# A change to a kernel

A Trainium2 kernel in Tile. Each change is traced through the code before it is run; then its result is given, and at the end why.

## The inputs

From the reference program:

~~~python
D_MODEL = 1024
BATCH = 1
SEQ = 256
DEPTH = 2
GRID_W = 64
CTX_LEN = 256
EPS = 1e-6
ROPE_THETA = 10000.0
Q_BLOCK = 128
FOURIER_WIDTH = D_MODEL // 4
FOURIER_GROUPS = 4
FOURIER_GROUP_DIM = FOURIER_WIDTH // FOURIER_GROUPS
DIFF_WIDTH = D_MODEL - FOURIER_WIDTH
DIFF_HEAD_DIM = 64
DIFF_V_DIM = 2 * DIFF_HEAD_DIM
DIFF_HEADS = DIFF_WIDTH // DIFF_V_DIM
IN_WIDTH_EVEN = 3 * DIFF_WIDTH + FOURIER_WIDTH
ATTN_SCALE = DIFF_HEAD_DIM ** -0.5
LAMBDA_STD = 0.1
CONV_WIDTH = 31
D_FF = -(-8 * D_MODEL // (3 * 256)) * 256
N_A_LAYERS = DEPTH // 2
N_B_LAYERS = DEPTH - N_A_LAYERS
D_RNN = D_MODEL
RG_HEADS = 4
RG_BLOCK = D_RNN // RG_HEADS
CONV_W = 4
RG_C = 8.0
HEAD_DIM = 128
N_HEADS = D_MODEL // HEAD_DIM
D_ATT = N_HEADS * HEAD_DIM
MOBA_BLOCK = 256
MOBA_TOPK = 3
Q_CHUNK = 16
NEG_INF = -1e30
_drawn_inputs = setup_inputs
def setup_inputs(seed=0):
    out = dict(first_inputs(seed))
    for name, value in second_inputs(seed + 1).items():
        if name != "x":
            out[name + "_2"] = value
    return out
def setup_inputs(seed=0):
    import zlib
    import numpy as np
    out = dict(_drawn_inputs(seed))
    spreads = {}
    factors = {'ev_lambda_q2': 8.0,
     'od_pw1_b': 8.0,
     'od_dw_b': 6.042,
     'od_ln_g': 3.55,
     'od_ln_b': 7.726,
     'od_pw2_b': 5.187,
     'norm_g_2': 5.685,
     'rg_conv_b_2': 7.574,
     'rg_b_a_2': 8.0,
     'rg_b_x_2': 8.0,
     'kv_norm_g_2': 8.0,
     'kv_mod_b_2': 8.0,
     'final_norm_g_2': 2.795}
    for name, (base, spread) in spreads.items():
        noise = np.random.default_rng([zlib.crc32(name.encode()), seed]).standard_normal(out[name].shape)
        drawn = base * np.exp(spread * noise) if base else spread * noise
        out[name] = jnp.asarray(drawn.astype(out[name].dtype))
    for name, factor in factors.items():
        out[name] = (out[name] * factor).astype(out[name].dtype)
    return out
~~~

## The kernel

This version passes the check below. Parts that the changes do not touch are left out, as marked.

~~~python
import math
from contextlib import ExitStack, contextmanager
import numpy as np
import concourse.bacc as bacc
import concourse.bass as bass
import concourse.tile as tile
from concourse import mybir
from concourse.bass_utils import run_bass_kernel_spmd
F32 = mybir.dt.float32
F32R = mybir.dt.float32r
AF = mybir.ActivationFunctionType
OP = mybir.AluOpType
AX = mybir.AxisListType
D = 1024
KT = 8
S = 256
FF = 2816
NF = FF // 256
EPS = 1e-6
HD = 6
TAPS = 31
HALO = TAPS // 2
NEG = -1e30
COLS = {}
def _layout():
    off = 0
    for name, n in [
        ("c", 8), ("c_ctx", 8), ("c_2", 8), ("mod_b", 160),
        ("mix_g0", 8), ("mix_g1", 8), ("ffn_g0", 8), ("ffn_g1", 8), ("norm_g20", 8), ("norm_g21", 8),
        ("subln_g", 1), ("lam", 4), ("pw1_b", 16), ("dw_b", 8), ("ln_g", 8), ("ln_b", 8), ("pw2_b", 8),
        ("final_g", 8), ("rg_conv_w", 32), ("rg_conv_b", 8), ("rg_b_a", 8), ("rg_b_x", 8),
        ("rg_lambda", 8), ("kv_norm_g", 8), ("final_norm_g_2", 8), ("dw_w", 256),
    ]:
        COLS[name] = (off, n)
        off += n
    return off
NCOLS = _layout()
def _constants():
# ... lines 39 to 51 left out
    quad = np.tile(np.eye(32, dtype=np.float32), (4, 1))
    ca = np.concatenate([ident, ones, sel, mask, quad], axis=1)
    t = np.arange(S, dtype=np.float64)
    ang = 2.0 * np.pi * (np.outer(t, t) % S) / S
    ct = np.cos(ang).astype(np.float32).reshape(2, 128, S).transpose(1, 0, 2).reshape(128, 2 * S)
    st = np.sin(ang).astype(np.float32).reshape(2, 128, S).transpose(1, 0, 2).reshape(128, 2 * S)
    c = np.arange(64, dtype=np.float64)
    angc = 2.0 * np.pi * (np.outer(c, c) % 64) / 64
    cc = np.zeros((128, 128), np.float32)
    sc = np.zeros((128, 128), np.float32)
    for b in range(2):
        cc[64 * b:64 * b + 64, 64 * b:64 * b + 64] = np.cos(angc) / 128.0
        sc[64 * b:64 * b + 64, 64 * b:64 * b + 64] = -np.sin(angc) / 128.0
    inv = (np.float32(10000.0) ** (-np.arange(0, 32, 2, dtype=np.float32) / np.float32(32))).astype(np.float32)
    row = np.repeat(np.arange(S // 64, dtype=np.float32), 64)
    col = np.tile(np.arange(64, dtype=np.float32), S // 64)
    a32 = np.concatenate([row[:, None] * inv, col[:, None] * inv], axis=-1).astype(np.float32)
    cos = np.tile(np.cos(a32).T, (4, 1)).astype(np.float32)
    sin = np.tile(np.sin(a32).T, (4, 1)).astype(np.float32)
    one_col = np.zeros((128, 64), np.float32)
    one_col[:, 32] = 1.0
    cb = np.concatenate([perm, cos, sin, ct, st, cc, sc, one_col], axis=1)
    return np.ascontiguousarray(ca), np.ascontiguousarray(cb)
CB_OFF = {"perm": (0, 128), "cos": (128, 256), "sin": (384, 256), "ct": (640, 512), "st": (1152, 512),
          "cc": (1664, 128), "sc": (1792, 128), "one_col": (1920, 64)}
NCB = 1984
SEG = {n: i for i, n in enumerate((
    "a0.sh1", "a0.sc1", "a0.g1", "a0.sh2", "a0.sc2", "a0.g2", "a1.sh1", "a1.sc1", "a1.g1", "a1.sh2", "a1.sc2",
    "a1.g2", "m0.sh", "m0.sc", "m0.g", "m1.sh", "m1.sc", "m1.g", "kv.sh", "kv.sc"))}
MV_ORDER = [("pe", "a0.sc1"), ("pe", "a0.sh1"), ("dve", "a0.g1"), ("dve", "a0.sh2"), ("dve", "a0.sc2"),
            ("pe", "a1.sh2"), ("dve", "a0.g2"), ("dve", "a1.sh1"), ("dve", "a1.sc1"), ("dve", "a1.g1"),
            ("pe", "a1.sc2"), ("dve", "m0.sh"), ("pe", "a1.g2"), ("pe", "m0.sc"),
            ("dve", "kv.sh"), ("dve", "kv.sc"), ("dve", "m1.sh"), ("dve", "m1.sc"), ("pe", "m0.g"), ("pe", "m1.g")]
class Weights:
    RAW = 3
    def __init__(self, rawp, hlp, load, split):
        self.rawp, self.load_, self.split_ = rawp, load, split
        self.slots = [("h", hlp)] * 5
        self.chunks, self.raws, self.halves, self.held = [], {}, {}, []
        self.loaded = self.done = self.used = 0
    def add(self, kind, src):
        self.chunks.append((kind, src))
    def load(self, n=1):
        while n and self.loaded < min(len(self.chunks), self.done // 2 + self.RAW):
            raw = self.rawp.tile([128, 2048], F32, name="raw", tag="raw")
            self.load_(raw, self.chunks[self.loaded][1])
            self.raws[self.loaded] = raw
            self.loaded += 1
            n -= 1
    def ahead(self, n=9):
        while n and self.slots and self.done < 2 * self.loaded:
            c, j = divmod(self.done, 2)
            kind = self.chunks[c][0]
            raw = self.raws[c]
            a = 8 if kind != "rows" else 4
            if kind == "cols":
                v = raw.rearrange("p (k m) -> p k m", k=8)[:, :, 128 * j:128 * j + 128]
            else:
                v = raw[:, 1024 * j:1024 * j + 1024].rearrange("p (k m) -> p k m", k=a)
            slot = self.slots.pop(0)
            hi, lo = [slot[1].tile([128, a, 1024 // a], F32R, name=slot[0] + t, tag=slot[0] + t) for t in ("hi", "lo")]
            self.split_(v, hi, lo)
            self.halves[self.done] = (hi, lo, slot)
            self.done += 1
            n -= 1
            if j:
                del self.raws[c]
            self.load(self.RAW)
    def get(self, n=1):
        self.slots += self.held
        self.load(self.RAW)
        self.ahead()
        out = [self.halves.pop(self.used + i) for i in range(n)]
        self.held = [x[2] for x in out]
        self.used += n
        return [x[:2] for x in out]
def body(ctx, tc, A):
    nc = tc.nc
    V, ACT, G, SP, PE = nc.vector, nc.scalar, nc.gpsimd, nc.sync, nc.tensor
    ET = mybir.EngineType
    ctx.enter_context(tc.manual_schedule(engines={ET.PE, ET.SP}))
    consts = ctx.enter_context(tc.tile_pool(name="consts", bufs=1))
    rawp = ctx.enter_context(tc.tile_pool(name="rawp", bufs=3))
    hlp = ctx.enter_context(tc.tile_pool(name="hlp", bufs=5))
    mvp = ctx.enter_context(tc.tile_pool(name="mvp", bufs=3))
    wk = ctx.enter_context(tc.tile_pool(name="wk", bufs=2))
    psm = ctx.enter_context(tc.tile_pool(name="psm", bufs=3, space=bass.MemoryType.PSUM))
    psa = ctx.enter_context(tc.tile_pool(name="psa", bufs=4, space=bass.MemoryType.PSUM))
    psv = ctx.enter_context(tc.tile_pool(name="psv", bufs=1, space=bass.MemoryType.PSUM))
    cols = consts.tile([128, NCOLS], F32, name="cols")
    SP.dma_start(cols, A["cols"])
    ca = consts.tile([128, 424], F32, name="ca")
    G.dma_start(ca, A["ca"])
    xT = consts.tile([128, KT, S], F32, name="xT")
    SP.dma_start(xT, A["xT"])
    def col(name, i=0, n=1):
        o = COLS[name][0] + i
        return cols[:, o:o + n]
    def cview(name):
        o, n = COLS[name]
        return cols[:, o:o + n]
    ident = ca[:, 0:128]
    ones = ca[:, 128:256]
    sel = ca[:, 256:264]
    mask = ca[:, 264:392]
    quad = ca[:, 392:424]
    eps = consts.tile([128, 1], F32, name="eps")
    V.memset(eps, EPS)
    onesd = consts.tile([128, 128], F32, name="onesd")
    V.memset(onesd, 1.0 / D)
    def mm_tile():
        return psm.tile([128, 512], F32, name="mm", tag="mm")
    def acc_tile():
        return psa.tile([128, 512], F32, name="acc", tag="acc")
    def tmp(name="t", w=256, pool=None, bufs=2):
        return (pool or wk).tile([128, w], F32, name=name, tag=f"{name}{w}", bufs=bufs)
    sc = consts.tile([128, 24], F32, name="sc")
    ACT.activation(sc, cols[:, 0:24], AF.Silu)
    st0 = consts.tile([128, KT, 32], F32, name="st0")
    V.tensor_copy(st0[:, :, 0:16], sc[:, 0:8, None].to_broadcast([128, 8, 16]))
    V.tensor_copy(st0[:, :, 16:32], sc[:, 8:16, None].to_broadcast([128, 8, 16]))
    mods = consts.tile([128, len(SEG), 8], F32, name="mods")
    modc = consts.tile([128, 2, 8], F32, name="modc")
    class mv:
        chunks = [(kind, SEG[s], q) for kind, s in MV_ORDER for q in range(4)]
        loaded = used = op = 0
        free = [("mvp", mvp)] * 3
        tiles = {}
        acc = None
        accp = None
        todo = []
        lag = 0
        ready = set()
    def mv_load(n=9):
        while n and mv.free and mv.loaded < len(mv.chunks):
            kind, s, q = mv.chunks[mv.loaded]
            if kind == "dve" and mv.loaded >= mv.used + 2:
                return
            name, pool = mv.free.pop(0)
            w = pool.tile([128, 2, 1024], F32, name=name, tag=name)
            for kk in range(2) if s < 2 and q == 3 else ():
                SP.dma_start(w[:, kk], A["mvw"][s, q, :, kk])
            if s >= 2 or q < 3:
                SP.dma_start(w, A["mvw"][s, q])
            mv.tiles[mv.loaded] = (w, (name, pool))
            mv.loaded += 1
            n -= 1
    def mv_next(kind):
        k, s, q = mv.chunks[mv.used]
        assert k == kind, (k, kind, s)
        if mv.used not in mv.tiles:
            mv_load(1)
        return mv.tiles[mv.used][0], s, q
    def mv_done():
        mv.free.append(mv.tiles.pop(mv.used)[1])
        mv.used += 1
        mv_load()
    def mv_finish(s, ps):
        row = wk.tile([128, 256], F32, name="mvrow", tag="mvrow", bufs=1)
        def out():
            pc = mm_tile()
            for j in range(2):
                PE.matmul(pc[:, 8 * j:8 * j + 8], row[:, 128 * j:128 * j + 128], sel, start=True, stop=True)
            v = pc[:, 0:16].rearrange("p (j g) -> p g j", j=2)
            mb = cview("mod_b").rearrange("p (s g j) -> p s g j", s=len(SEG), g=4)[:, s]
            V.tensor_tensor(out=mods[:, s].rearrange("p (g j) -> p g j", g=4), in0=v[:, 0:4], in1=mb, op=OP.add)
            if s < 2:
                V.tensor_tensor(out=modc[:, s].rearrange("p (g j) -> p g j", g=4), in0=v[:, 4:8], in1=mb, op=OP.add)
            mv.ready.add(s)
        with later():
            ACT.activation(row, ps, AF.Copy)
        mv.todo.insert(0, out)
    def tick():
        if mv.todo:
            mv.todo.pop(0)()
    def flush():
        while mv.todo:
            tick()
    def mod(name):
        if SEG[name] not in mv.ready:
            flush()
        assert SEG[name] in mv.ready, name
        return mods[:, SEG[name]]
    def pump(n):
        for _ in range(n):
            w, s, q = mv_next("pe")
            if q == 0:
                flush()
                mv.ps = psv.tile([128, 256], F32, name="mvps", tag="mvps")
            o = 0 if s < 12 else 16
            for kk in range(2):
                k = 2 * q + kk
                st = st0[:, k] if s < 2 else sc[:, o + k:o + k + 1].to_broadcast([128, 32])
                for g in range(4):
                    PE.matmul(mv.ps[32 * g:32 * g + 32], st, w[:, kk, 256 * g:256 * g + 256],
                              start=(k == 0), stop=(k == KT - 1), skip_group_check=True, tile_position=(0, 32 * g))
            mv_done()
            if q == 3:
                ps = mv.ps
                mv.todo.append(lambda: mv_finish(s, ps))
    def dve_tick(n):
        for _ in range(n):
            if mv.used >= len(mv.chunks) or mv.chunks[mv.used][0] != "dve":
                return
            w, s, q = mv_next("dve")
            kk, half = divmod(mv.op, 2)
            k = 2 * q + kk
            o = 0 if s < 12 else 16
            c = sc[:, o + k:o + k + 1]
            cs = slice(512 * half, 512 * half + 512)
            if k == 0 and half == 0:
                flush()
                mv.acc = mv.accp()
            with later():
                if k == 0:
                    V.tensor_scalar(mv.acc[:, cs], w[:, kk, cs], c, None, op0=OP.mult)
                else:
                    V.scalar_tensor_tensor(out=mv.acc[:, cs], in0=w[:, kk, cs], scalar=c, in1=mv.acc[:, cs],
                                           op0=OP.mult, op1=OP.add)
            mv.op = (mv.op + 1) % 4
            if mv.op == 0:
                mv_done()
                if q == 3:
                    def sums(acc=mv.acc, s=s):
                        ps = psv.tile([128, 256], F32, name="mvps", tag="mvps")
                        for g in range(4):
                            PE.matmul(ps[32 * g:32 * g + 32], ones[:, 0:32], acc[:, 256 * g:256 * g + 256],
                                      start=True, stop=True, skip_group_check=True, tile_position=(0, 32 * g))
                        mv_finish(s, ps)
                    mv.todo += [lambda: None] * mv.lag + [sums]
    crit = []
    @contextmanager
    def later():
        with ExitStack() as st:
            for i in crit:
                st.enter_context(tc.issue_after(i))
            yield
    def gain(name, scale, g):
        t = consts.tile([128, KT], F32, name=name)
        V.scalar_tensor_tensor(out=t, in0=scale, scalar=1.0, in1=g, op0=OP.add, op1=OP.mult)
        return t
    def load(raw, src):
        SP.dma_start(raw.rearrange("p (a b) -> p a b", a=src.shape[1]), src if len(src.shape) == 3 else
                     src.rearrange("p a b -> p (a b)"))
    def split(raw, hi, lo):
        with later():
            ACT.activation(hi, raw, AF.Copy)
            V.tensor_tensor(out=lo, in0=raw, in1=hi, op=OP.subtract)
    W = Weights(rawp, hlp, load, split)
    for c in (3, 4, 5, 0, 1, 2):
# ... lines 302 to 306 left out
    def add_ffn(l):
        for f in range(NF + 1):
            if f < NF:
                W.add("cols", A[f"w13_{l}"][2 * f])
                W.add("cols", A[f"w13_{l}"][2 * f + 1])
            if f:
                W.add("down", A[f"w2_{l}"][f - 1])
# ... lines 314 to 335 left out
    def mm3k(ps, whl, xhl, k, kx, first, last, xs=None):
        hi, lo = whl
        xh, xl = xhl[:2]
        rh = xh[:, kx] if xs is None else xh[:, kx, xs]
        rl = xl[:, kx] if xs is None else xl[:, kx, xs]
        PE.matmul(ps, hi[:, k], rh, start=first, stop=False, skip_group_check=True)
        PE.matmul(ps, hi[:, k], rl, start=False, stop=False, skip_group_check=True)
        PE.matmul(ps, lo[:, k], rh, start=False, stop=last, skip_group_check=True)
    def mm3(pss, whls, xhl, ks=range(KT), xs=None, bank=1, before=None):
        n = len(ks)
        for i, k in enumerate(ks):
            if before:
                before(k)
            for b, (ps, whl) in enumerate(zip(pss, whls)):
                mm3k(ps, whl, xhl, k, k, i == 0 and b % bank == 0, i == n - 1, xs)
    def hilo(hi, lo, t, bias=None):
        if bias is None:
            a = ACT.activation(hi, t, AF.Copy)
            b = V.tensor_tensor(out=lo, in0=t, in1=hi, op=OP.subtract)
        else:
            a = ACT.activation(hi, t, AF.Identity, bias=bias)
            b = V.scalar_tensor_tensor(out=lo, in0=t, scalar=bias, in1=hi, op0=OP.add, op1=OP.subtract)
        return [a.ins, b.ins]
    def project(nblocks, hl, evac, first=2, hook=None, ks=range(KT), before=None, n=0):
# ... lines 360 to 371 left out
    class Sums:
        def __init__(self, n=1, dve=0, weights=None, to=None):
            self.ps = mm_tile()
            self.n, self.pend, self.count, self.at, self.dve, self.acc = n, [], 0, 0, dve, None
            self.w, self.to = weights, to
        def add(self, *ts):
            if self.count < self.dve:
                if self.acc is None:
                    self.acc = ts
                else:
                    to = self.acc if self.to is None else self.to
                    for o, a, t in zip(to, self.acc, ts):
                        V.tensor_tensor(out=o, in0=a, in1=t, op=OP.add)
                    self.acc = to
                if self.count == self.dve - 1:
                    self.pend.append(self.acc)
            else:
                self.pend.append(ts)
            self.count += 1
        def square(self, x):
            sq = tmp("sa", bufs=2) if self.count == 0 and self.dve else tmp("sq", bufs=4)
            ACT.activation(sq, x, AF.Square)
            self.add(sq)
        def pe(self):
            last = KT - max(self.dve - 1, 0) - 1
            for ts in self.pend:
                for i, t in enumerate(ts):
                    for j in range(2):
                        o = self.ps[:, 2 * i + j:2 * i + j + 1] if self.w is None else self.ps[:, j:j + 3:2]
                        r = onesd[:, 0:1] if self.w is None else self.w[:, self.at]
                        PE.matmul(o, t[:, 128 * j:128 * j + 128], r,
                                  start=(self.at == 0 and i + j == 0), stop=(self.at == last), skip_group_check=True)
                self.at += 1
            self.pend = []
    def spread(v, room=acc_tile):
        n = v.shape[1]
        dg = wk.tile([128, 4, 128], F32, name="dg", tag="dg", bufs=1)[:, 0:n]
        for j in range(n):
            V.tensor_scalar(dg[:, j], ident, v[:, j:j + 1], None, op0=OP.mult)
        ps = room()[:, 0:128 * n]
        PE.matmul(ps, ones, dg.rearrange("p a b -> p (a b)"), start=True, stop=True)
        return ps
    def small(n=2):
        return wk.tile([128, n], F32, name="sm", tag=f"sm{n}", bufs=4)
    dum = consts.tile([128, 1], F32, name="dum")
    def preload(func):
        ACT.activation(dum, eps, func)
    def inverse(sums):
        r = small()
        ACT.activation(r, sums.ps[:, 0:2], AF.Sqrt, bias=eps)
        V.reciprocal(r, r)
        return r
    def rstd(sums, fillers=0):
        sums.pe()
        pump(fillers)
        return spread(inverse(sums))
    hn = []
    def htile():
        pool = hn[0]
        hn.reverse()
        hh = pool.tile([128, KT, S + 2], F32R, name="hhi", tag="hhi")
        hl = pool.tile([128, KT, S + 2], F32R, name="hlo", tag="hlo")
        return hh[:, :, 0:S], hl[:, :, 0:S], hh, hl
    def modulated(x, rb, gn, sh, hl, ks=range(KT)):
        hi, lo = hl[:2]
        for k in ks:
            t = tmp("ht")
            V.scalar_tensor_tensor(out=t, in0=x[:, k], scalar=gn[:, k:k + 1], in1=rb, op0=OP.mult, op1=OP.mult)
            last = hilo(hi[:, k], lo[:, k], t, bias=sh[:, k:k + 1])
        return last
    class Raw:
        def __init__(self, g, sh, hl=None):
            self.g, self.sh = g, sh
            self.hl = hl or htile()[2:]
            hi, lo = self.hl
            v = sh[:, :, None].to_broadcast([128, KT, 2])
            ACT.activation(hi[:, :, S:], v, AF.Copy)
            V.tensor_tensor(out=lo[:, :, S:], in0=v, in1=hi[:, :, S:], op=OP.subtract)
        def add(self, n):
            hi, lo = self.hl
            g = self.g[:, n:n + 1]
            ACT.activation(hi[:, n, 0:S], xT[:, n], AF.Identity, scale=g)
            V.scalar_tensor_tensor(out=lo[:, n, 0:S], in0=xT[:, n], scalar=g, in1=hi[:, n, 0:S],
                                   op0=OP.mult, op1=OP.subtract)
        def products(self, sums, chain=inverse):
            ws = W.get(4)
            crit.clear()
            pss = [acc_tile()[:, 0:S + 2] for _ in range(4)]
            def before(k):
                if k == 2:
                    sums.pe()
                    self.r = chain(sums)
                if k == 4:
                    self.rb = spread(self.r, mm_tile)
            mm3(pss, ws, self.hl, before=before)
            return pss
        def normed(self):
            h = htile()
            crit[:] = modulated(xT, self.rb, self.g, self.sh, h)
            self.rs = tmp("sa", bufs=2)
            with later():
                ACT.activation(self.rs, self.rb, AF.Copy)
            return h
        def settle(self, ps):
            t, b = tmp("sq", bufs=4), small(1)
            V.tensor_copy(b, ps[:, S:S + 1])
            V.tensor_tensor(out=t, in0=ps[:, 0:S], in1=self.rs, op=OP.mult)
            return t, b
    def residual(ps, n, gate):
        V.scalar_tensor_tensor(out=xT[:, n], in0=ps, scalar=gate[:, n:n + 1], in1=xT[:, n],
                               op0=OP.mult, op1=OP.add)
    def residual_project(hl, gate, raw=None, ks=range(KT), before=None):
        sums = Sums(1, KT)
        def evac(n, ps):
            residual(ps, n, gate)
            sums.square(xT[:, n])
            if raw:
                raw.add(n)
        preload(AF.Sqrt)
        project(KT, hl, evac, 4, None, ks, before)
        return sums
    def ffn(fp, raw, pss, gate, cols2, hook, following):
        hl = raw.normed()
        acc = []
        sums = nxt = None
        def down(f, ghl):
            nonlocal sums, nxt
            w2 = W.get(2)
            last = f == NF - 1
            order = [(j, n) for j in range(2) for n in range(KT)]
            if last:
                g = mod(gate)
                nxt = following()
                sums = Sums(1, 6) if cols2 is None else Sums(1, 0, cols2)
                order = [(j, n) for m in range(4) for n in (2 * m, 2 * m + 1) for j in range(2)]
            if not acc:
                acc.extend(acc_tile().rearrange("p (a b) -> p a b", a=2) for _ in range(4))
            for i, (j, n) in enumerate(order):
                hi, lo = w2[j]
                o = acc[n // 2][:, n % 2]
                first = f == 0 and j == 0
                fin = last and j == 1
                gh, gl = ghl[0][:, j], ghl[1][:, j]
                PE.matmul(o, hi[:, n], gh, start=(first and n % 2 == 0), stop=False, skip_group_check=True)
                PE.matmul(o, hi[:, n], gl, start=False, stop=False, skip_group_check=True)
                PE.matmul(o, lo[:, n], gh, start=False, stop=fin, skip_group_check=True)
                if last and i % 4 == 3:
                    sums.pe()
                    for n in (i // 2 - 1, i // 2):
                        residual(acc[n // 2][:, n % 2], n, g)
                        sums.square(xT[:, n])
                        nxt.add(n)
        prev = None
        for f in range(NF):
            gh = fp.tile([128, 2, 256], F32R, name="gh", tag="gh", bufs=2)
            gl = fp.tile([128, 2, 256], F32R, name="gl", tag="gl", bufs=2)
            def evac(j, ps):
                s = tmp("fs")
                ACT.activation(s, ps[:, 0:256], AF.Silu)
                g = tmp("fg")
                V.tensor_tensor(out=g, in0=s, in1=ps[:, 256:512], op=OP.mult)
                hilo(gh[:, j], gl[:, j], g)
            if f == 0:
                for j in range(2):
                    t, b = raw.settle(pss[2 * j])
                    s = tmp("fs")
                    ACT.activation(s, t, AF.Silu, bias=b)
# ... lines 539 to 556 left out
            if f == NF - 1:
                preload(AF.Sqrt)
            if prev is not None:
                down(*prev)
                hook()
# ... lines 562 to 564 left out
    with ExitStack() as p1:
        l0 = p1.enter_context(tc.tile_pool(name="l0", bufs=1, reuse_waits="tile"))
        ksb = l0.tile([128, HD * 512], F32, name="ksb", tag="ksb").rearrange("p (a b) -> p a b", a=HD)
        qz = l0.tile([128, HD * 512], F32, name="qz", tag="qz").rearrange("p (a c b) -> p a c b", a=HD, c=2)
        fsb = l0.tile([128, 2, 256], F32, name="fsb")
        fw = l0.tile([128, 2, 128], F32, name="fw")
        vsb = l0.tile([128, 3072], F32, name="vsb", tag="vsb").rearrange("p (a b) -> p a b", a=4)
        cb = l0.tile([128, KT * (S + 2)], F32, name="cb", tag="cb")
        def cbv(name):
            o, n = CB_OFF[name]
            return cb[:, o:o + n]
# ... lines 576 to 593 left out
        with ExitStack() as p0:
            cxp = p0.enter_context(tc.tile_pool(name="cxp", bufs=1, reuse_waits="tile"))
            hh = cxp.tile([128, KT, 512], F32R, name="h0hi")
            hl_ = cxp.tile([128, KT, 512], F32R, name="h0lo")
# ... lines 598 to 608 left out
            lp = l0.tile([128, 2], F32, name="lp")
# ... lines 610 to 612 left out
            le = l0.tile([128, 2], F32, name="le")
            ACT.activation(le, pl[:, 0:2], AF.Exp)
            lam = l0.tile([128, 1], F32, name="lam")
            V.scalar_tensor_tensor(out=lam, in0=le[:, 0:1], scalar=0.2, in1=le[:, 1:2], op0=OP.add, op1=OP.subtract)
            e = consts.tile([128, 8], F32, name="e")
            z = consts.tile([128, 8], F32, name="z")
            z2 = consts.tile([128, 8], F32, name="z2")
            pz = consts.tile([128, 8], F32, name="pz")
            sp4 = consts.tile([128, 8], F32, name="sp4")
            nsp4 = consts.tile([128, 8], F32, name="nsp4")
            sp2 = consts.tile([128, 8], F32, name="sp2")
# ... lines 624 to 639 left out
            hb = consts.tile([128, 2, 8], F32, name="hb")
# ... lines 641 to 652 left out
            vacc = cxp.tile([128, 1024], F32, name="vacc")
            mv.accp = lambda: vacc
            def rope(src, outs):
                pr = mm_tile()[:, 0:256]
                PE.matmul(pr, cbv("perm"), src, start=True, stop=True)
                t1 = tmp("rp1", pool=cxp)
                V.tensor_tensor(out=t1, in0=src, in1=cbv("cos"), op=OP.mult)
                t2 = tmp("rp2", pool=cxp, bufs=1)
                V.tensor_tensor(out=t2, in0=pr, in1=cbv("sin"), op=OP.mult)
                for (p0_, p1_, o) in outs:
                    V.tensor_tensor(out=o, in0=t1[p0_:p1_], in1=t2[p0_:p1_], op=OP.add)
            pend = []
            def ropes():
                while pend:
                    rope(*pend.pop(0))
            pk = [mm_tile(), mm_tile()]
            mm3(pk, W.get(2), (hh, hl_))
            crit.clear()
            for h in range(HD):
# ... lines 672 to 679 left out
                ACT.activation(kr, ps[:, 256:512], AF.Copy)
                pend.append((kr, [(0, 128, ksb[:, h, 256:512])]))
                tick()
                dve_tick(3 if h else 0)
            for h in range(HD):
# ... lines 685 to 688 left out
                ACT.activation(kr, ps, AF.Copy)
                pend.append((kr, [(0, 64, qz[0:64, h, 0]), (64, 128, qz[64:128, h, 1])]))
                tick()
                dve_tick(2)
            def rows(ws, tb, hh, hl_):
                ps = mm_tile()[:, 0:256]
                ts = slice(128 * tb, 128 * tb + 128)
                for k in range(KT):
                    hi, lo = ws[k // 4]
                    PE.matmul(ps, hh[:, k, ts], hi[:, k % 4], start=(k == 0), stop=False)
                    PE.matmul(ps, hh[:, k, ts], lo[:, k % 4], start=False, stop=False)
                    PE.matmul(ps, hl_[:, k, ts], hi[:, k % 4], start=False, stop=(k == KT - 1))
                return ps
            for c in range(4):
                ws = W.get(2)
                for tb in (range(4) if c < 3 else range(2, 4)):
# ... lines 705 to 711 left out
                    dve_tick(2)
            while mv.chunks[mv.used][0] == "dve":
                dve_tick(1)
            flush()
        with ExitStack() as p2:
            at = p2.enter_context(tc.tile_pool(name="at", bufs=2, reuse_waits="tile"))
            osb = at.tile([128, HD, 256], F32, name="osb", tag="osb", bufs=1)
            pss = psv.tile([128, 256], F32, name="mvps", tag="mvps")[0:32]
            sg = at.tile([128, 1], F32, name="sg", tag="sg", bufs=1)
# ... lines 721 to 723 left out
            def scores(i):
                h, qb = divmod(i, 2)
                p = at.tile([128, 2, 512], F32, name="p", tag="p")
                s = at.tile([128, 8], F32, name="s", tag="s", bufs=4)
                for c in range(2):
                    sp_ = acc_tile()
                    PE.matmul(sp_, qz[:, h, c, 128 * qb:128 * qb + 128], ksb[:, h], start=True, stop=True)
                    V.tensor_reduce(out=s[:, c:c + 1], in_=sp_, axis=AX.X, op=OP.max)
                    V.tensor_scalar(s[:, 2 + c:3 + c], s[:, c:c + 1], -0.125, None, op0=OP.mult)
                    ACT.activation(p[:, c], sp_, AF.Exp, bias=s[:, 2 + c:3 + c], scale=0.125,
                                   accum_out=s[:, 4 + c:5 + c])
                half[i] = (p, s)
            def combine(i):
                p, s = half[i]
                V.reciprocal(s[:, 6:8], s[:, 4:6])
                V.tensor_scalar(s[:, 7:8], s[:, 7:8], lam, None, op0=OP.mult)
                V.tensor_scalar(p[:, 1], p[:, 1], s[:, 7:8], None, op0=OP.mult)
                V.scalar_tensor_tensor(out=p[:, 0], in0=p[:, 0], scalar=s[:, 6:7], in1=p[:, 1],
                                       op0=OP.mult, op1=OP.subtract)
            def turn(i):
                h, qb = divmod(i, 2)
                p, _ = half.pop(i)
                if qb == 0:
                    aTs[h] = at.tile([128, 4, 256], F32, name="aT", tag="aT")
                pt = mm_tile()
                for kb in range(4):
                    PE.transpose(pt[:, 128 * kb:128 * kb + 128], p[:, 0, 128 * kb:128 * kb + 128], ident)
                ACT.activation(aTs[h][:, :, 128 * qb:128 * qb + 128], pt.rearrange("p (a b) -> p a b", a=4), AF.Copy)
            sqs = {}
            def values(h):
                aT = aTs.pop(h)
                po = mm_tile()[:, 0:256]
                for kb in range(4):
                    PE.matmul(po, vsb[:, kb, 128 * h:128 * h + 128], aT[:, kb], start=(kb == 0), stop=(kb == 3))
                ACT.activation(osb[:, h], po, AF.Copy)
                sqs[h] = tmp("sq", bufs=4)
                ACT.activation(sqs[h], osb[:, h], AF.Square)
            def squares(h):
                PE.matmul(pss, cbv("one_col")[:, 32 - h:64 - h], sqs.pop(h), start=(h == 0), stop=(h == HD - 1),
                          skip_group_check=True)
            ct = cbv("ct").rearrange("p (a b) -> p a b", a=2)
            stt = cbv("st").rearrange("p (a b) -> p a b", a=2)
            pqs, pzs = [], []
            def times(cbk):
# ... lines 768 to 773 left out
                if cbk == 0:
                    t = at.tile([128, 512], F32, name="pqs", tag="pqs", bufs=1)
                else:
                    t = wk.tile([128, 4, 128], F32, name="dg", tag="dg", bufs=1).rearrange("p a b -> p (a b)")
                ACT.activation(t, pq, AF.Copy)
                pqs.append(t)
            def channels(cbk):
                pz = mm_tile()[:, 0:256]
                PE.matmul(pz, cbv("cc"), pqs[cbk][:, 0:256], start=True, stop=False)
                PE.matmul(pz, cbv("sc"), pqs[cbk][:, 256:512], start=False, stop=True)
                zs = tmp("fs")
                ACT.activation(zs, pz, AF.Copy)
                pzs.append(zs)
            def groups(cbk):
                pf = mm_tile()[:, 0:256]
                PE.matmul(pf, fw[:, cbk], pzs[cbk], start=True, stop=True)
                t = tmp("fg")
                ACT.activation(t, pf, AF.Copy)
                hilo(oh[:, HD + cbk], ol[:, HD + cbk], t)
            def subln(h):
                pb = mm_tile()[:, 0:256]
                PE.matmul(pb, ident[0:32, h:h + 1].to_broadcast([32, 128]), rr[0:32], start=True, stop=True)
                t = tmp("ht")
                V.scalar_tensor_tensor(out=t, in0=osb[:, h], scalar=sg, in1=pb, op0=OP.mult, op1=OP.mult)
                hilo(oh[:, h], ol[:, h], t)
            NH = 2 * HD
# ... lines 800 to 814 left out
            oh = l0.tile([128, HD * 512], F32R, name="oh", tag="ksb")[:, 0:KT * S]
            ol = l0.tile([128, HD * 512], F32R, name="ol", tag="qz")[:, 0:KT * S]
# ... lines 817 to 823 left out
            rt = at.tile([128, 256], F32, name="rt", tag="rt", bufs=1)
            ACT.activation(rt[0:32], pss, AF.Sqrt, bias=eps[0:32], scale=1.0 / 128)
            rr = at.tile([128, 256], F32, name="rr", tag="rr", bufs=1)
            V.reciprocal(rr[0:32], rt[0:32])
            rh = l0.tile([128, 3072], F32R, name="rh", tag="vsb")[:, 0:KT * (S + 2)]
            rl = l0.tile([128, KT * (S + 2)], F32R, name="rl", tag="cb")
# ... lines 830 to 834 left out
    hn += [ctx.enter_context(tc.tile_pool(name=f"hn{i}", bufs=1, reuse_waits="tile")) for i in range(2)]
    mvx = ctx.enter_context(tc.tile_pool(name="mvx", bufs=1, reuse_waits="tile"))
    mv.free.append(("mvx", mvx))
    W.slots.append(("x", mvx))
    mv_load()
    with tc.tile_pool(name="f0", bufs=1, reuse_waits="tile") as fp:
        mv.accp = lambda: fp.tile([128, 1024], F32, name="vacc", tag="vacc")
        raw, sums = ffn(fp, raw, pss, "a0.g2", None, lambda: dve_tick(2),
                        lambda: Raw(gain("g1", mod("a1.sc1"), cview("mix_g1")), mod("a1.sh1")))
        while mv.chunks[mv.used][0] == "dve":
            dve_tick(1)
    pss = raw.products(sums)
    hl = raw.normed()
    with ExitStack() as p3:
        cv = p3.enter_context(tc.tile_pool(name="cv", bufs=1, reuse_waits="tile"))
        mv.accp = lambda: cv.tile([128, 1024], F32, name="vacc", tag="vacc")
        PADW = 288
        XW = S + 28
        up = cv.tile([128, 3, PADW], F32, name="up")
        G.memset(up, 0.0)
        vv = cv.tile([128, KT, S], F32, name="vv")
# ... lines 856 to 858 left out
        def glu(n, pa, pg, ba=None, bg=None):
            ba = pw1b[:, n:n + 1] if ba is None else ba
            bg = pw1b[:, 8 + n:9 + n] if bg is None else bg
            sg = tmp("fs")
            ACT.activation(sg, pg, AF.Sigmoid, bias=bg)
            V.scalar_tensor_tensor(out=up[:, n % 3, HALO:HALO + S], in0=pa, scalar=ba, in1=sg,
                                   op0=OP.add, op1=OP.mult)
            x4 = cv.tile([128, 4, XW], F32, name="x4", tag="x4", bufs=3)
            for t in range(4):
                SP.dma_start(x4[32 * t:32 * t + 32], up[:, n % 3, t:t + XW])
            x4s[n] = x4
        def taps(n):
            w4 = cv.tile([128, 4, 8, 32], F32, name="w4", tag="w4", bufs=2)
            with later():
                V.tensor_tensor(out=w4, in0=quad[:, None, None, :].to_broadcast([128, 4, 8, 32]),
                                in1=dww[:, n, :, :, None].to_broadcast([128, 4, 8, 32]), op=OP.mult)
            w4s[n] = w4
        macc = cv.tile([128, 256], F32, name="macc")
        s4 = cv.tile([128, 256], F32, name="s4")
        sq0 = cv.tile([128, 256], F32, name="sq0")
        sums = Sums(2, KT - 1, to=(macc, sq0))
        def center(n):
            V.tensor_tensor(out=vv[:, n], in0=vv[:, n], in1=s4, op=OP.subtract)
            sq = tmp("sq", bufs=4)
            ACT.activation(sq, vv[:, n], AF.Square)
            sums.add(vv[:, n], sq)
        def conv(n):
            x4, w4 = x4s.pop(n), w4s.pop(n)
            pc = acc_tile()[:, 0:256]
            for r in range(8):
# ... lines 889 to 898 left out
        def shift():
            pm = mm_tile()[:, 0:256]
            PE.matmul(pm, onesd, macc, start=True, stop=True)
            ACT.activation(s4, pm, AF.Copy, scale=2.0)
# ... lines 903 to 927 left out
        gb = cv.tile([128, KT], F32, name="gb")
        V.tensor_tensor(out=gb, in0=gate, in1=cview("pw2_b"), op=OP.mult)
# ... lines 930 to 943 left out
        V.tensor_tensor(out=var, in0=m2, in1=m2, op=OP.mult)
        V.tensor_tensor(out=var, in0=sums.ps[:, 2:4], in1=var, op=OP.subtract)
        ACT.activation(var, var, AF.Sqrt, bias=eps)
        V.reciprocal(rn[:, 0:2], var)
        V.scalar_tensor_tensor(out=rn[:, 2:4], in0=m2, scalar=-1.0, in1=rn[:, 0:2], op0=OP.mult, op1=OP.mult)
        rnb = spread(rn)
        pump(1)
        sh, sl, _, _ = htile()
# ... lines 952 to 961 left out
        raw = Raw(gain("gf1", mod("a1.sc2"), cview("ffn_g1")), mod("a1.sh2"))
        sums = residual_project((sh, sl), gate, raw)
    with tc.tile_pool(name="f1", bufs=1, reuse_waits="tile") as fp:
        mv.accp = lambda: fp.tile([128, 1024], F32, name="vacc", tag="vacc")
        fg = cview("final_g")
        fg2 = consts.tile([128, KT, 2], F32, name="fg2")
        V.memset(fg2, 1.0 / D)
        V.tensor_tensor(out=fg2[:, :, 1], in0=fg2[:, :, 1], in1=fg, op=OP.mult)
        V.tensor_tensor(out=fg2[:, :, 1], in0=fg2[:, :, 1], in1=fg, op=OP.mult)
        def following():
            g2 = gain("g2", mod("m0.sc"), cview("norm_g20"))
            V.tensor_tensor(out=g2, in0=g2, in1=fg, op=OP.mult)
            return Raw(g2, mod("m0.sh"))
        pss = raw.products(sums)
        raw, sums = ffn(fp, raw, pss, "a1.g2", fg2, lambda: dve_tick(2), following)
        while mv.chunks[mv.used][0] == "dve":
            dve_tick(1)
    r1c = small()
    def chain(sums):
        r = small()
        V.tensor_scalar(r, sums.ps[:, 0:2], EPS, EPS * EPS, op0=OP.mult, op1=OP.add)
        V.tensor_tensor(out=r, in0=r, in1=sums.ps[:, 2:4], op=OP.add)
        ACT.activation(r, r, AF.Sqrt)
        V.reciprocal(r, r)
        ACT.activation(r1c, sums.ps[:, 0:2], AF.Sqrt, bias=eps)
        V.reciprocal(r1c, r1c)
        return r
    pss = raw.products(sums, chain)
    hl = raw.normed()
    with ExitStack() as p4:
        rg = p4.enter_context(tc.tile_pool(name="rg", bufs=1, reuse_waits="tile"))
        ub = rg.tile([128, KT, S + 3], F32, name="ub")
        G.memset(ub[:, :, 0:3], 0.0)
        cu = rg.tile([128, KT, S], F32, name="cu")
        av = rg.tile([128, KT, S], F32, name="av")
        a2 = rg.tile([128, KT, S], F32, name="a2")
        tv = ub.rearrange("p k s -> p (k s)")[:, 0:KT * S].rearrange("p (k s) -> p k s", k=KT)
        uh, ul, _, _ = htile()
        cw = cview("rg_conv_w").rearrange("p (k t) -> p k t", k=KT)
        last = []
        def evac_u(n, ps):
            if n < 4:
                t, b = raw.settle(ps)
                ACT.activation(ub[:, n, 3:3 + S], t, AF.Identity, bias=b)
                ps = ub[:, n, 3:3 + S]
            else:
                ACT.activation(ub[:, n, 3:3 + S], ps, AF.Copy)
            ACT.activation(cu[:, n], ps, AF.Identity, scale=cw[:, n, 3:4], bias=col("rg_conv_b", n))
            for t in range(3):
                V.scalar_tensor_tensor(out=cu[:, n], in0=ub[:, n, t:t + S], scalar=cw[:, n, t:t + 1],
                                       in1=cu[:, n], op0=OP.mult, op1=OP.add)
            last[:] = hilo(uh[:, n], ul[:, n], cu[:, n])
        for n in range(4):
            evac_u(n, pss[n])
        pump(4)
        project(KT, hl, evac_u, 1, n=4)
        r1 = spread(r1c)
        wax = W.get(4)
        bv = cu
        crit[:] = last
        def gates(n):
            hd, j = divmod(n, 2)
            ps = mm_tile()
            mm3([ps[:, 0:256]], [wax[j]], (uh, ul), (2 * hd, 2 * hd + 1))
            mm3([ps[:, 256:512]], [wax[2 + j]], (uh, ul), (2 * hd, 2 * hd + 1))
            th = tmp("fs")
            ACT.activation(th, ps[:, 0:256], AF.Tanh, bias=hb[:, 0, n:n + 1], scale=0.5)
            th2 = tmp("fg")
            ACT.activation(th2, ps[:, 256:512], AF.Tanh, bias=hb[:, 1, n:n + 1], scale=0.5)
            V.tensor_scalar(av[:, n], th, 1.0, sp4[:, n:n + 1], op0=OP.add, op1=OP.mult)
            V.scalar_tensor_tensor(out=bv[:, n], in0=th2, scalar=1.0, in1=cu[:, n], op0=OP.add, op1=OP.mult)
        def decay(n0, n1):
            for t, f, c in ((a2, AF.Exp, -2.0), (tv, AF.Tanh, 1.0), (av, AF.Exp, -1.0)):
                ACT.activation(t[:, n0:n1], av[:, n0:n1], f, scale=c)
            for n in range(n0, n1, 2):
                V.scalar_tensor_tensor(out=tv[:, n:n + 2], in0=a2[:, n:n + 2], scalar=1.0, in1=tv[:, n:n + 2],
                                       op0=OP.add, op1=OP.mult)
        for n in range(KT):
            gates(n)
            if n in (3, 5, 7):
                decay({3: 0, 5: 4, 7: 6}[n], n + 1)
        for n in range(KT):
            with later():
                V.scalar_tensor_tensor(out=xT[:, n], in0=xT[:, n], scalar=fg[:, n:n + 1], in1=r1,
                                       op0=OP.mult, op1=OP.mult)
        ACT.activation(tv, tv, AF.Sqrt, scale=0.25)
        hn.reverse()
        yh, yl, _, _ = htile()
        def evac_g(n, ps):
            V.tensor_tensor(out=bv[:, n], in0=tv[:, n], in1=bv[:, n], op=OP.mult)
            hs = tmp("fs")
            V.tensor_tensor_scan(hs, av[:, n], bv[:, n], 0.0, OP.mult, OP.add)
            sg = tmp("fg")
            ACT.activation(sg, ps, AF.Silu)
            V.tensor_tensor(out=hs, in0=hs, in1=sg, op=OP.mult)
            hilo(yh[:, n], yl[:, n], hs)
        project(KT, hl, evac_g, first=1)
        raw = Raw(gain("gk", mod("kv.sc"), cview("kv_norm_g")), mod("kv.sh"))
        sums = residual_project((yh, yl), mod("m0.g"), raw)
    ga = gain("ga", mod("m1.sc"), cview("norm_g21"))
    sha = mod("m1.sh")
    pss = raw.products(sums)
    hk = raw.normed()
    with ExitStack() as p5:
        ab = p5.enter_context(tc.tile_pool(name="ab", bufs=2, reuse_waits="tile"))
        ha = htile()
        pump(4)
        assert mv.used == len(mv.chunks)
        kk, vb, qq = [mvp.tile([128, 2, 1024], F32, name="mvp", tag="mvp") for _ in range(3)]
        kk, qq = [t.rearrange("p a (k s) -> p (a k) s", s=S) for t in (kk, qq)]
        for n in range(4):
            t, b = raw.settle(pss[n])
            ACT.activation(kk[:, n], t, AF.Identity, bias=b)
        modulated(xT, raw.rs, ga, sha, ha)
        project(KT, hk, lambda n, ps: ACT.activation(kk[:, n], ps, AF.Copy), 1, n=4)
        project(KT, ha, lambda n, ps: ACT.activation(qq[:, n], ps, AF.Copy), 1)
        oh = ab.tile([128, KT, S], F32R, name="oh", bufs=1)
        ol = ab.tile([128, KT, S], F32R, name="ol", bufs=1)
        sm = 128.0 ** -0.5
        probs, pTs, sgs = {}, {}, {}
        def scores2(h):
            s = ab.tile([128, 8], F32, name="s2", tag="s2", bufs=6)
            ps = []
            for qb in range(2):
                w = 128 * (qb + 1)
                sp_ = acc_tile()[:, 0:w]
                PE.matmul(sp_, qq[:, h, 128 * qb:128 * qb + 128], kk[:, h, 0:w], start=True, stop=True)
                p = ab.tile([128, 256], F32, name="p2", tag="p2", bufs=8)[:, 0:w]
                if qb:
                    V.tensor_copy(p[:, 0:128], sp_[:, 0:128])
                V.tensor_tensor(out=p[:, w - 128:w], in0=sp_[:, w - 128:w], in1=mask, op=OP.add)
                V.tensor_reduce(out=s[:, 4 * qb:4 * qb + 1], in_=p, axis=AX.X, op=OP.max)
                V.tensor_scalar(s[:, 4 * qb + 1:4 * qb + 2], s[:, 4 * qb:4 * qb + 1], -sm, None, op0=OP.mult)
                ACT.activation(p, p, AF.Exp, bias=s[:, 4 * qb + 1:4 * qb + 2], scale=sm,
                               accum_out=s[:, 4 * qb + 2:4 * qb + 3])
                ps.append(p)
            probs[h] = (ps, s)
        def norm2(h):
            ps, s = probs[h]
            for qb in range(2):
                V.reciprocal(s[:, 4 * qb + 3:4 * qb + 4], s[:, 4 * qb + 2:4 * qb + 3])
                V.tensor_scalar(ps[qb], ps[qb], s[:, 4 * qb + 3:4 * qb + 4], None, op0=OP.mult)
        def turn2(h):
            ps, s = probs.pop(h)
            pt = mm_tile()
            for qb in range(2):
                for kb in range(qb + 1):
                    PE.transpose(pt[:, 256 * kb + 128 * qb:256 * kb + 128 * qb + 128],
                                 ps[qb][:, 128 * kb:128 * kb + 128], ident)
            pT = ab.tile([128, 2, 256], F32, name="pT", tag="pT")
            ACT.activation(pT[:, 0], pt[:, 0:256], AF.Copy)
            ACT.activation(pT[:, 1, 128:256], pt[:, 384:512], AF.Copy)
            pTs[h] = pT
        def values2(h):
            pT = pTs.pop(h)
            po = mm_tile()[:, 0:256]
            hs_ = slice(128 * h, 128 * h + 128)
            PE.matmul(po, vb[:, 0, hs_], pT[:, 0], start=True, stop=False, skip_group_check=True)
            PE.matmul(po[:, 128:256], vb[:, 1, hs_], pT[:, 1, 128:256], start=False, stop=True, skip_group_check=True)
            t = tmp("ht")
            V.tensor_tensor(out=t, in0=sgs.pop(h), in1=po, op=OP.mult)
            hilo(oh[:, h], ol[:, h], t)
        def gate2(h):
            ps = mm_tile()[:, 0:256]
            mm3([ps], W.get(1), ha)
            sg = tmp("fg")
            ACT.activation(sg, ps, AF.Silu)
            sgs[h] = sg
        scores2(0)
        scores2(1)
        norm2(0)
        for c in range(4):
            ws = W.get(2)
            for tb in range(2):
                ps = rows(ws, tb, *hk[:2])
                ACT.activation(vb[:, tb, 256 * c:256 * c + 256], ps, AF.Copy)
            norm2(2 * c + 1)
            turn2(2 * c)
# ... lines 1140 to 1151 left out
        sums = residual_project((oh, ol), mod("m1.g"))
# ... lines 1153 to 1159 left out
def _chunks(w):
    k, n = w.shape
    return w.reshape(8, 128, n // 256, 256).transpose(2, 1, 0, 3)
def _col(v):
    return np.asarray(v).reshape(-1, 128).T
# ... lines 1165 to 1215 left out
def kernel(**inputs):
    arrays = _layout_inputs(inputs)
    nc = bacc.Bacc("TRN2", target_bir_lowering=False, num_devices=1)
    A = {k: nc.dram_tensor(f"{k}_d", v.shape, mybir.dt.from_np(v.dtype), kind="ExternalInput").ap()
         for k, v in arrays.items()}
    A["out"] = nc.dram_tensor("out_d", (KT, 128, S), F32, kind="ExternalOutput").ap()
    with tile.TileContext(nc) as tc, ExitStack() as ctx:
        body(ctx, tc, A)
    r = run_bass_kernel_spmd(nc, [{f"{k}_d": v for k, v in arrays.items()}], core_ids=[0])
    y = r.results[0]["out_d"]
    return np.ascontiguousarray(y.reshape(D, S).T.reshape(1, S, D))
~~~

## The check

Each version is built for the chip and then run in the instruction-level simulator with its race detector on. The run must end, and the outputs must be finite and agree with the reference within bounds. A version can fail by a data race, a semaphore race, a deadlock, NaN or inf, wrong values, a read of memory that it has not written, or a refusal by the build. The simulator fills memory that was never written with NaN and refuses most reads of bytes that still belong to an earlier tile. Tile gives a tile its slot at its first write; tiles of one tag take their slots in the order in which the code first writes them, while other ready work may be reordered; a deadlock over slots is found when the kernel is built. The race detector takes semaphore waits and drains, with what follows from them, as order. Queue order serves between TensorE's matmuls and transposes, except in the row-tile case below; on another engine it does not order a compute instruction's write after an earlier compute instruction's read, whatever the distance. It also counts as data races, when nothing orders them, two engines on one PSUM bank and 32-partition quadrant, reads included; two matmuls from different row tiles of one tiling mode into one bank and quadrant; and two Pool instructions in which different Q7 cores both read or both write the same 16 partitions, the cores being counted from each operand's start partition. A wait on an engine's compute instruction covers its earlier compute instructions. Most reads of SBUF or PSUM bytes last written under another tensor's name are refused, padding included.

## Change 1, to the kernel above

~~~diff
--- before.py
+++ after.py
@@ -109,7 +109,12 @@
             else:
                 v = raw[:, 1024 * j:1024 * j + 1024].rearrange("p (k m) -> p k m", k=a)
             slot = self.slots.pop(0)
-            hi, lo = [slot[1].tile([128, a, 1024 // a], F32R, name=slot[0] + t, tag=slot[0] + t) for t in ("hi", "lo")]
+            if slot[0] == "mvp":
+                t = slot[1].tile([128, 2, 1024], F32R, name="mvp", tag="mvp")
+                hi, lo = [t[:, i].rearrange("p (k m) -> p k m", k=a) for i in range(2)]
+            else:
+                hi, lo = [slot[1].tile([128, a, 1024 // a], F32R, name=slot[0] + t, tag=slot[0] + t)
+                          for t in ("hi", "lo")]
             self.split_(v, hi, lo)
             self.halves[self.done] = (hi, lo, slot)
             self.done += 1
@@ -203,7 +208,7 @@
             mv_load(1)
         return mv.tiles[mv.used][0], s, q
     def mv_done():
-        mv.free.append(mv.tiles.pop(mv.used)[1])
+        (mv.free if mv.used != 8 else W.slots).append(mv.tiles.pop(mv.used)[1])
         mv.used += 1
         mv_load()
     def mv_finish(s, ps):
@@ -461,7 +466,7 @@
                 if k == 2:
                     sums.pe()
                     self.r = chain(sums)
-                if k == 4:
+                if k == 4 - (sums.w is None):
                     self.rb = spread(self.r, mm_tile)
             mm3(pss, ws, self.hl, before=before)
             return pss
@@ -474,8 +479,9 @@
             return h
         def settle(self, ps):
             t, b = tmp("sq", bufs=4), small(1)
-            V.tensor_copy(b, ps[:, S:S + 1])
-            V.tensor_tensor(out=t, in0=ps[:, 0:S], in1=self.rs, op=OP.mult)
+            with later():
+                V.tensor_copy(b, ps[:, S:S + 1])
+                V.tensor_tensor(out=t, in0=ps[:, 0:S], in1=self.rs, op=OP.mult)
             return t, b
     def residual(ps, n, gate):
         V.scalar_tensor_tensor(out=xT[:, n], in0=ps, scalar=gate[:, n:n + 1], in1=xT[:, n],
@@ -1067,7 +1073,7 @@
         ha = htile()
         pump(4)
         assert mv.used == len(mv.chunks)
-        kk, vb, qq = [mvp.tile([128, 2, 1024], F32, name="mvp", tag="mvp") for _ in range(3)]
+        kk, vb, qq = [p.tile([128, 2, 1024], F32, name=n, tag=n) for n, p in (("mvp", mvp), ("mvp", mvp), ("mvx", mvx))]
         kk, qq = [t.rearrange("p a (k s) -> p (a k) s", s=S) for t in (kk, qq)]
         for n in range(4):
             t, b = raw.settle(pss[n])
~~~

### Trace

1. The hunks in order.
 - `Weights.ahead`: a slot named "mvp" gives one [128, 2, 1024] F32R tile of pool `mvp`, tag "mvp", and `hi`/`lo` are its two halves. Other slots are unchanged.
 - `mv_done`: after chunk 8 the slot goes to `W.slots` instead of `mv.free`.
 - `products`: `spread` is emitted at k = 3 when `sums.w is None`, else at k = 4 (one `mm` PSUM tile, `dg`).
 - `settle`: the two VectorE operations are put under `later()`.
 - p5: `kk` and `vb` come from tag "mvp", `qq` from pool `mvx`, tag "mvx".

2. Shapes of the new halves. `t[:, i]` is [128, 1024]. For "cols" or "down", a = 8 gives [128, 8, 128]; for "rows", a = 4 gives [128, 4, 256]. The else branch builds [128, a, 1024 // a], the same shapes. `split` writes `hi` by ACT and `lo` by VectorE over all 1024 elements, so both 4 KiB halves are written before `hi[:, k]` or `lo[:, k]` is read on PE. The tile is 8 KiB per partition under either dtype, so the tag does not grow. F32R operands come from ACT and VectorE writes into F32R tiles, as with the other slots. The name `t` is reused only as a local. The shapes agree.

3. Which slot does chunk 8 hand over? `MV_ORDER` has 4 chunks per segment: chunks 0 to 3 are a0.sc1, 4 to 7 a0.sh1, and 8 is a0.g1 q = 0, kind "dve". It is consumed in `dve_tick`, at the latest by `while mv.chunks[mv.used][0] == "dve"` at the end of p0. `mvx` is appended to `mv.free` only after p2, so the popped entry is ("mvp", mvp). That has the (name, pool) form that `slot[0]`, `slot[1]` expect. The test uses `mv.used` before its increment, so it holds exactly once. `W` is a name of `body`, bound before the ticks.

4. Can the modulation loader starve with two slots? At used = 8 the dve limit `mv.loaded >= mv.used + 2` allows chunks 8 and 9 loaded, one slot free. `mv_done` pops 8 and gives its slot away; used = 9, loaded = 10, and 10 >= 11 is false, so chunk 10 takes the free slot. Now 9 and 10 are held and `mv.free` is empty. The next `mv_done` returns chunk 9's slot and loads 11. A middle trip in `pump` does the same: one is freed, one loaded. After p2 `mvx` makes three. If `mv.used not in mv.tiles`, nothing is loaded and all the slots are free, so `mv_load(1)` finds one. At chunk 79 nothing more is loaded. No lookup fails.

5. Can tag "mvp", with bufs=3, be overcommitted? The two mv entries and the one W entry permit three live tiles. The W entry returns through `self.slots += self.held` at the next `get`, whose code stands after the PE matmuls reading the previous halves. Thus each new "mvp" tile displaces one whose last reader is earlier in the code. A first W tile there waits for chunk 8's DVE reads, which precede `mv_done`. Later an SP load may wait on PE reads of a W half, again earlier code. PE and SP are manually scheduled in code order, and first writes within the tag follow code order, so every such edge points backwards in the code and no cycle forms. Reuse of the bytes waits for the old tile's release, which Tile makes depend on all its accessors.

6. The end of the tag, in p5. `assert mv.used == len(mv.chunks)` stands before `kk`, `vb`, `qq`. The two mv entries for "mvp" are then idle, one may hold weights, and `mvx` is idle too. Suspicion: `vb` is first written late, at `ACT.activation(vb[:, tb, ...])`, while W tiles come between. Take `kk` in one slot, an old W tile in a second, a new W tile in the third: `vb` needs the old W tile released, and its PE reads were coded before the new one could be created. It then gets that slot, and the next W tile waits on the PE reads of the present one. At most three are needed, even on the last trip. The suspicion fails.

7. `qq` in "mvx". The pool was entered on `ctx` and is still open; tag "mvx" has [128, 2, 1024] F32 there through `mv_load`, so no bytes are added. W's "x" slot uses "xhi" and "xlo", separate tags. The last mvx chunk was read by `pump(4)` matmuls before. `qq` is rearranged to [128, 8, 256] and filled by the `project` evacuation into `qq[:, n]` ahead of `scores2(0)`; `project`'s body is partly left out, and its call is unaltered.

8. `products` at k = 3. `4 - (sums.w is None)` is 3 or 4, an integer inside `range(KT)`. At k = 2 `sums.pe()` and `chain(sums)` set `self.r`, so it exists at k = 3 before `spread`. The PE matmul in `spread` waits on `dg` from VectorE, which waits on `r`, on ACT's Sqrt and on `sums.ps`, whose matmuls were issued before k = 2's products. PE is delayed at worst by one k less of cover. The `mm` tiles held are `sums.ps` and the `spread` tile, two of three; `dg` has one slot, released by matmuls earlier in the code. All `sums` passed are `Sums` objects with `w`. For `fg2` the trip remains 4.

9. `settle` under `later()`. `products` clears `crit`, then `normed` sets it to `modulated`'s last ACT and VectorE instructions. The printed callers, f == 0 in `ffn`, `evac_u` for n < 4, and p5, stand after `normed`. The added edges run from VectorE instructions to an earlier VectorE instruction. Could the crit instruction need something that `settle` frees? `pss` holds all four `acc` tiles until the settles. `modulated` needs `rb` in an `mm` tile, an `ht` tile and the `htile` slots freed by earlier PE reads; none is an `acc` tile. `rs` is an ACT copy of `rb` after the same crit. So no loop closes. The NoSync edge adds only order; the data waits of `ps`, `self.rs`, `t` and `b` remain Tile's own.

10. PSUM and port hazards. `settle` reads one PSUM tensor with `rs` in SBUF; the Trainium skill's PSUM page allows VectorE one PSUM tensor input. `rb` is read by VectorE and ACT in the same bank, and by that page such pairs collide, but both accesses are on a Tile tile whose same-bank pairs are ordered. All the new SBUF operands start at partition 0, so quadrants agree.

11. Weighing. No fault was met. The riskiest new access is the weight split's write into a slot of tag "mvp" that modulation loads and `vb` also use; it is closed by `self.slots += self.held` with the single hand-over at `mv.used != 8`, which keeps three tiles live, and by `qq` moving to `mvx`. The remaining doubt is a slot cycle that only the builder would show. The forecast is a pass.

Verdict before the run: it passes the check (chance of passing: 90 in 100).

### Result

The version passed the check.

## Why change 1 passed

A near version deadlocked:

~~~text
DeadlockException: Deadlock detected!
Tile mvp_9808 (needed by I-10320, InstActivation from kernel.py::1143) is waiting for a slot of tag 'mvp' (without tag= or offset=, a tile's tag is its name) of pool 'mvp' (bufs=3); all of that tag's slots are held by mvp_10292, mvp_9807, mvp_9809.
Tile hhi_10485 (needed by I-10487, InstActivation from kernel.py::303) is waiting for a slot of tag 'hhi' (without tag= or offset=, a tile's tag is its name) of pool 'hlp' (bufs=5); all of that tag's slots are held by hhi_10160, hhi_10192, hhi_10222, hhi_10359, hhi_10365.
[cut]
~~~

From that version to this one:

~~~diff
--- before.py
+++ after.py
@@ -1074,5 +1074,5 @@
         pump(4)
         assert mv.used == len(mv.chunks)
-        kk, vb, qq = [mvp.tile([128, 2, 1024], F32, name="mvp", tag="mvp") for _ in range(3)]
+        kk, vb, qq = [p.tile([128, 2, 1024], F32, name=n, tag=n) for n, p in (("mvp", mvp), ("mvp", mvp), ("mvx", mvx))]
         kk, qq = [t.rearrange("p a (k s) -> p (a k) s", s=S) for t in (kk, qq)]
         for n in range(4):
~~~

The easiest place to break is tag "mvp" in p5. It has three slots; `mv_done` now lends one to `Weights`, and `kk` and `vb` stay live there while the weight stream goes on. `qq` comes from `mvx` under tag "mvx", so kk, vb and one weight tile at a time fit in three slots. `vb` is first written late, after other weight tiles. An older one standing in its way can be released, because `self.slots += self.held` returns the slot in code only after its matmuls.

The near version kept `for _ in range(3)` in `mvp`: kk, vb, qq and a weight tile are four tiles for three slots. Its message has mvp_9808 waiting while mvp_10292, mvp_9807 and mvp_9809 hold the slots. By creation order these are likely vb, a weight tile, kk and qq. kk and qq are read later by `scores2`. The weight tile, split ahead, likely has its reads on PE behind the `rows` matmuls, whose PSUM tiles free only when ACT has written `vb`. So no holder can let go; the waiting hhi_10485 is likely the weight stream stalled behind them.

The deciding rule comes from the message and the given account of Tile: a tile takes its slot at its first write, and a tag with all `bufs` slots held must wait for a release. The build raised this, so nothing reached a chip.

The trace in hindsight. The forecast was right. Steps 6 and 7 decided it: at most three tiles of "mvp" are needed in p5, with `qq` in "mvx", whose bytes weights use only under xhi and xlo. Recounted: chunk 8 is a0.g1 with q = 0, the tile is 8 KiB per partition, and 80 chunks leave 79 as the last. 

Step 9 lists three callers of `settle`, but much of p3 is left out, and `project`'s body too, so that list rests on printed lines only. The result settles step 11's doubt about a slot cycle that only the builder would show. The near run's deadlock shows at the place that step 6 suspected, `vb`'s late first write.

To carry over. When a slot of a shared tag is lent to a prefetching stream, count the tiles later allocated straight from that tag that stay live, plus the lent one, against `bufs`, taking each from its first write.
